# A change to a kernel

A Trainium2 kernel in Tile for eight cores. Each change is traced through the code before it is run; then its result is given, and at the end why.

## The inputs

From the reference program:

~~~python
D_MODEL = 1024
BATCH = 1
SEQ = 1024
DEPTH = 1
ATT_HEADS = 16
ATT_KV_HEADS = 4
ATT_GROUP = ATT_HEADS // ATT_KV_HEADS
ATT_HEAD_DIM = 64
WINDOW = 128
DN_HEADS = 8
DN_HEAD_DIM = 128
CONV_K = 4
CHUNK = 64
D_FF = 4 * D_MODEL
ATT_Q_W = ATT_HEADS * ATT_HEAD_DIM
ATT_KV_W = ATT_KV_HEADS * ATT_HEAD_DIM
DN_W = DN_HEADS * DN_HEAD_DIM
IN_SPLITS = (ATT_Q_W, ATT_KV_W, ATT_KV_W, DN_W, DN_W, DN_W, DN_W, DN_HEADS, DN_HEADS, D_MODEL, D_MODEL)
D_IN = ATT_Q_W + 2 * ATT_KV_W + 4 * DN_W + 2 * DN_HEADS + 2 * D_MODEL
ALPHA = (2 * DEPTH) ** 0.25
BETA_INIT = (8 * DEPTH) ** -0.25
LN_EPS = 1e-5
RMS_EPS = 1e-6
ADA_SCALE = 0.2
kernel_name = "hybrid_swa_sink_gdn_parallel_deepnorm_adaln"
_drawn_inputs = setup_float32
def setup_float32(seed: int = 0) -> dict:
    key = jax.random.key(0)
    ks = jax.random.split(key, 24)
    nrm = jax.random.normal
    L, D = DEPTH, D_MODEL
    dt = jnp.exp(jax.random.uniform(ks[8], (L, DN_HEADS), minval=np.log(1e-3), maxval=np.log(1e-1)))
    return {
        "x": nrm(ks[0], (BATCH, SEQ, D), jnp.float32),
        "c": nrm(ks[1], (BATCH, D), jnp.float32),
        "w_ada": nrm(ks[2], (L, D, 6 * D), jnp.float32) * (ADA_SCALE * D ** -0.5),
        "b_ada": nrm(ks[3], (L, 6 * D), jnp.float32) * 0.01,
        "w_in": nrm(ks[4], (L, D, D_IN), jnp.float32) * D ** -0.5,
        "conv_w": nrm(ks[5], (L, CONV_K, 3 * DN_W), jnp.float32) * CONV_K ** -0.5,
        "a_log": jnp.log(jax.random.uniform(ks[6], (L, DN_HEADS), minval=1.0, maxval=16.0)),
        "dt_bias": dt + jnp.log(-jnp.expm1(-dt)),
        "sinks": nrm(ks[7], (L, ATT_HEADS), jnp.float32),
        "dn_norm_w": 1.0 + 0.02 * nrm(ks[9], (L, DN_HEAD_DIM), jnp.float32),
        "w_oa": nrm(ks[10], (L, ATT_Q_W, D), jnp.float32) * ATT_Q_W ** -0.5,
        "w_ob": nrm(ks[11], (L, DN_W, D), jnp.float32) * DN_W ** -0.5,
        "w_out": nrm(ks[12], (L, D, D), jnp.float32) * (BETA_INIT * D ** -0.5),
        "ln1_g": 1.0 + 0.02 * nrm(ks[13], (L, D), jnp.float32),
        "ln1_b": 0.02 * nrm(ks[14], (L, D), jnp.float32),
        "w_ff1": nrm(ks[15], (L, D, D_FF), jnp.float32) * D ** -0.5,
        "b_ff1": 0.02 * nrm(ks[16], (L, D_FF), jnp.float32),
        "w_ff2": nrm(ks[17], (L, D_FF, D), jnp.float32) * (BETA_INIT * D_FF ** -0.5),
        "b_ff2": 0.02 * nrm(ks[18], (L, D), jnp.float32),
        "ln2_g": 1.0 + 0.02 * nrm(ks[19], (L, D), jnp.float32),
        "ln2_b": 0.02 * nrm(ks[20], (L, D), jnp.float32),
    }
def setup_float32(seed=0):
    import zlib
    import numpy as np
    out = dict(_drawn_inputs(seed))
    spreads = {}
    factors = {'b_ada': 4.918,
     'sinks': 200.0,
     'dn_norm_w': 24.949,
     'ln1_b': 2.77,
     'b_ff1': 4.669,
     'b_ff2': 4.067,
     'ln2_g': 22.849,
     'ln2_b': 23.695,
     'w_oa': 4.531,
     'ln1_g': 2.677}
    for name, (base, spread) in spreads.items():
        noise = np.random.default_rng([zlib.crc32(name.encode()), seed]).standard_normal(out[name].shape)
        drawn = base * np.exp(spread * noise) if base else spread * noise
        out[name] = __import__('jax').numpy.asarray(drawn.astype(out[name].dtype))
    for name, factor in factors.items():
        out[name] = (out[name] * factor).astype(out[name].dtype)
    return out
def setup_inputs():
    return {k: jnp.asarray(v).astype(jnp.bfloat16) for k, v in setup_float32(0).items()}
~~~

## The kernel

This version passes the check below. Parts that the changes do not touch are left out, as marked.

~~~python
import numpy as np
import ml_dtypes
from concourse import mybir
from concourse.replica_groups import get_cc_xor_peer_info
import concourse.bass as bass
import concourse.tile as tile
BF = mybir.dt.bfloat16
F32 = mybir.dt.float32
AF = mybir.ActivationFunctionType
ALU = mybir.AluOpType
AX = mybir.AxisListType
G = [list(range(8))]
ALPHA = 2.0 ** 0.25
P = 128
def input_shard_spec():
    a = ("core_a", "core_b", "hbm")
    return {
        "w_ada": (None, a, None),
        "c": (None, a),
        "sinks": (None, a),
        "a_log": (None, a),
        "dt_bias": (None, a),
    }
# ... lines 24 to 42 left out
def kernel(tc, ins, outs):
# ... lines 44 to 47 left out
    cst_dram = nc.inline_tensor(_constants(), name="cmats")
    def bc(ap, n):
        return ap.unsqueeze(2).to_broadcast([ap.shape[0], ap.shape[1], n])
    def bcm(ap, n):
        return ap.unsqueeze(1).to_broadcast([ap.shape[0], n, ap.shape[1]])
    def after(a, b, sync=True):
        cls = mybir.DependencyClass.Sync if sync else mybir.DependencyClass.NoSync
        tc.add_manual_dep(a.ins, b.ins.name, mybir.DependencyInfo(cls, mybir.DependencyReason.DATA), reason="order")
    cpool = tc.tile_pool(name="const", bufs=1)
    bpool = tc.tile_pool(name="big", bufs=1)
    ppool = tc.tile_pool(name="psum", bufs=1, space=bass.MemoryType.PSUM)
    with cpool as cp, bpool as bp, ppool as ps:
        def mm():
            return dict(tag="mm", bufs=2)
        def tr():
            return dict(tag="tr", bufs=2)
        def at():
            return dict(tag="at", bufs=2)
        K = 1024
        def big(shape, name, off, dt=BF):
            return bp.tile(list(shape), dt, name=name, offset=int(off * K))
# ... lines 69 to 72 left out
        xr = [big([P, 2, 1024], f"xr{b}", 33 + 4 * b) for b in range(4)]
# ... lines 74 to 78 left out
        cb = cp.tile([P, 1], BF, name="cb")
        pack = cp.tile([P, P], BF, name="pack")
        pack2 = cp.tile([P, P], BF, name="pack2")
        nc.vector.memset(pack[:], 0.0)
        nc.vector.memset(pack2[:], 0.0)
        with tc.manual_schedule(engines={mybir.EngineType.SP}):
# ... lines 85 to 89 left out
            def load_x(j):
                return nc.sync.dma_start(out=xr[j][:], in_=x[j * 256:(j + 1) * 256, :].rearrange("(b p) d -> p b d", p=P))
# ... lines 92 to 94 left out
            T_OFF = {"k": 2560, "q": 1536, "v": 3584, "a": 0}
            T_IDX = {"k": 0, "q": 1, "v": 2, "a": 3}
            def load_T(t):
                i = T_IDX[t]
                return nc.sync.dma_start(out=wT[:, :, i * P:(i + 1) * P], in_=winv[:, :, bass.ds(pid * P + T_OFF[t], P)])
            ident = cp.tile([P, P], BF, name="ident")
            ones = cp.tile([P, P], BF, name="ones")
# ... lines 102 to 105 left out
            mhalf = cp.tile([P, 16], F32, name="mhalf")
            nc.gpsimd.memset(mhalf[:], -0.5)
            cm = cp.tile([P, 1280], BF, name="cm")
            MASK = {l: cm[:, (l - 1) * 64:l * 64] for l in range(2, 6)}
# ... lines 110 to 112 left out
            cth = cp.tile([P, 1], F32, name="cth")
            cact = cp.tile([P, 1], BF, name="cact")
# ... lines 115 to 117 left out
            mod = cp.tile([P, 48], F32, name="mod")
            def mod_partial(t0, t1, nm):
                n = t1 - t0
                pm = ps.tile([P, n], F32, name="pm" + nm, **tr())
                for t in range(t0, t1):
                    nc.tensor.matmul(pm[:, t - t0:t - t0 + 1], lhsT=wada[:, t * P:(t + 1) * P], rhs=cact[:], start=True, stop=True)
                part = cp.tile([P, n], F32, name="modp" + nm)
                return part, nc.vector.tensor_copy(part[:], pm[:])
            def mod_reduce(t0, t1, nm, part):
                gat = cp.tile([P, 8, t1 - t0], F32, name="modg" + nm)
                with tc.collective(replica_groups=G, shared_outs=[gat[:]], sems=1) as cc:
                    inc = cc.remote_dma_broadcast_einops(gat[:], part[:], remote_sem=cc.sems[0], repeat="R p f -> S p R f")
                    cc.wait_inc(cc.sems[0], inc, acquire=[gat[:]])
                return nc.vector.tensor_reduce(mod[:, t0:t1], gat[:].rearrange("p r f -> p f r"), axis=AX.X, op=ALU.add)
            part, part_done = mod_partial(0, 16, "a")
            after(load_T("k"), part_done)
            mod_reduce(0, 16, "a", part)
            after(load_x(2), part_done)
            after(load_x(3), part_done)
            nc.sync.dma_start(out=wB[:, :, 128:144], in_=winv[:, :, 5632:5648])
            nc.sync.dma_start(out=wB[:, :, 0:64], in_=winv[:, :, bass.ds(kv * 64 + 1280, 64)])
            nc.sync.dma_start(out=wB[:, :, 64:128], in_=winv[:, :, bass.ds(kv * 64 + 1024, 64)])
            load_T("q")
            sml = cp.tile([P, 4], BF, name="sml")
            nc.sync.dma_start(out=sml[:, 0:1], in_=ins["a_log"][:, :].to_broadcast([P, 1]))
            nc.sync.dma_start(out=sml[:, 1:2], in_=ins["dt_bias"][:, :].to_broadcast([P, 1]))
            nc.sync.dma_start(out=sml[:, 2:4], in_=ins["sinks"][:, :].to_broadcast([P, 2]))
            nc.sync.dma_start(out=cm[:], in_=cst_dram[:, :])
            load_T("v")
            load_T("a")
            nc.sync.dma_start(out=wA[:], in_=winv[:, :, bass.ds(pid * P + 4608, P)])
            nc.sync.dma_start(out=pack2[0:8, :], in_=ins["ln1_g"][0].rearrange("(a b) -> a b", b=P))
            nc.sync.dma_start(out=pack2[8:16, :], in_=ins["ln1_b"][0].rearrange("(a b) -> a b", b=P))
            nc.sync.dma_start(out=pack2[16:48, :], in_=ins["b_ff1"][0].rearrange("(a b) -> a b", b=P))
            nc.sync.dma_start(out=pack2[48:49, :], in_=ins["dn_norm_w"][:, :])
            nc.sync.dma_start(out=wada[:, 2048:6144], in_=w_ada[:, 2048:6144])
            for i in (1,):
                last_load = nc.sync.dma_start(out=wg[i][:], in_=winv[:, :, 5648 + 512 * i:6160 + 512 * i])
        XT = (dict(tag="c0"), dict(tag="c1"), at(), at())
        def x_transposes(hf):
            tiles = []
            for kp in range(4):
                xt = ps.tile([P, 2, 512], BF, name=f"xt{hf}{kp}", **(XT[kp] if hf == 0 or kp > 1 else tr()))
                for b in range(4):
                    for kk in range(2):
                        k = 2 * kp + kk
                        nc.tensor.transpose(xt[:, kk, b * P:(b + 1) * P], xr[2 * hf + b // 2][:, b % 2, k * P:(k + 1) * P], ident[:])
                tiles.append(xt)
            return tiles
        packT = cp.tile([P, 60], F32, name="packT")
        pk = ps.tile([P, P], BF, name="pk", **tr())
        nc.tensor.transpose(pk[:], pack[:], ident[:])
        nc.vector.tensor_copy(packT[:], pk[:, 0:60])
        xts = x_transposes(0)
        mod1 = cp.tile([P, 8], F32, name="mod1")
        nc.vector.tensor_scalar(mod1[:], in0=packT[:, 20:28], scalar1=1.0, scalar2=None, op0=ALU.add)
        nc.vector.tensor_tensor(mod[:, 0:8], in0=mod[:, 0:8], in1=packT[:, 12:20], op=ALU.add)
        mod_done = nc.vector.tensor_tensor(mod[:, 8:16], in0=mod[:, 8:16], in1=mod1[:], op=ALU.add)
        def u_evac(hf, tiles):
            for k in range(8):
                src = tiles[k // 2][:, k % 2, :]
                dst = uT[:, k, hf * 512:(hf + 1) * 512]
                if k not in (1, 4, 6):
                    last = nc.vector.tensor_scalar(dst, in0=src, scalar1=mod[:, 8 + k:9 + k], scalar2=mod[:, k:k + 1], op0=ALU.mult, op1=ALU.add)
                else:
                    nc.scalar.activation(dst, src, AF.Identity, bias=mod[:, k:k + 1], scale=mod[:, 8 + k:9 + k])
            return last
        u_evac(0, xts)
        u_done = u_evac(1, x_transposes(1))
        def CW(t, j):
            return dgw[:, j * 3 + {"q": 0, "k": 1, "v": 2}[t], :]
        nc.gpsimd.tensor_tensor(out=dgw[:], in0=bcm(ident[:], 12), in1=bc(packT[:, 0:12], P), op=ALU.mult)
        gG = cp.tile([P, 2048], BF, name="gG")
        uTo = cp.tile([P, 8, P], BF, name="uTo")
        gt = {"g1": big([P, 1024], "gtg1", 26), "g2": cp.tile([P, 1024], BF, name="gtg2")}
        gt_rows = []
        obT = cp.tile([P, 8, P], BF, name="obT")
        oaT = cp.tile([P, 8, P], BF, name="oaT")
        with tc.tile_pool(name="ph1", bufs=1) as wp:
            EOFF = {"qz": 96, "kT2": 100, "hk": 120, "Kb": 122, "KbT": 124, "ATm": 124, "Kh": 126, "Moff": 128, "TTb00": 130, "TTb01": 131, "TTb10": 132, "TTb11": 133, "Mbd": 134, "vb": 61}
            def w2(name, shape=(P, 8, P)):
                if name in EOFF:
                    return big(shape, name, EOFF[name])
                return wp.tile(list(shape), BF, name=name, tag={"glhs": "gl", "dge": "gl", "sqk": "obr", "sqq": "obr"}.get(name, name))
# ... lines 202 to 206 left out
            def proj_T(t, hf):
                i = T_IDX[t]
                p = ps.tile([P, 512], F32, name=f"pj{t}{hf}", **mm())
                for k in range(8):
                    nc.tensor.matmul(p[:], lhsT=wT[:, k, i * P:(i + 1) * P], rhs=uT[:, k, hf * 512:(hf + 1) * 512], start=(k == 0), stop=(k == 7))
                return p
            def conv_silu(t):
                slot = {"k": 0, "q": 1, "v": 0}[t]
                if t == "k":
                    xc = big([P, 1027], "xc" + t, 106)
                else:
                    xc = wp.tile([P, 2048], BF, name="xc" + t, tag={"q": "AQ", "v": "XY"}[t])
                h = w2("h" + t, (P, 1024))
                nc.gpsimd.memset(xc[:, 0:3], 0.0)
                for hf in range(2):
                    p = proj_T(t, hf)
                    nc.scalar.activation(xc[:, 3 + hf * 512:3 + (hf + 1) * 512], p[:], AF.Copy)
                    y = ps.tile([P, 512], F32, name=f"y{t}{hf}", **(XT[hf] if t == "k" else mm()))
                    for j in range(4):
                        nc.tensor.matmul(y[:], lhsT=CW(t, j), rhs=xc[:, hf * 512 + j:hf * 512 + j + 512], start=(j == 0), stop=(j == 3))
                    s = slice(hf * 512, (hf + 1) * 512)
                    th = big([P, 512], f"th{t}{hf}", 33 + 4 * slot + 2 * hf, F32)
                    nc.scalar.activation(th[:], y[:], AF.Tanh, scale=0.5)
                    nc.vector.scalar_tensor_tensor(h[:, s], in0=th[:], scalar=1.0, in1=y[:], op0=ALU.add, op1=ALU.mult)
                return h
            def inv_norm(h, nm, mul):
                sq = w2("sq" + nm, (P, 1024))
                nc.vector.tensor_tensor(sq[:], in0=h[:], in1=h[:], op=ALU.mult)
                pss = ps.tile([P, 8], F32, name="ss" + nm, **tr())
                for n in range(8):
                    nc.tensor.matmul(pss[:, n:n + 1], lhsT=sq[:, n * P:(n + 1) * P], rhs=ones[:, 0:1], start=True, stop=True)
                r = wp.tile([P, 8], F32, name="r" + nm)
                nc.vector.tensor_scalar(r[:], in0=pss[:], scalar1=mul, scalar2=4e-6 * mul, op0=ALU.mult, op1=ALU.add)
                ri = wp.tile([P, 8], F32, name="ri" + nm)
                return ri, nc.gpsimd.tensor_tensor(out=ri[:], in0=r[:], in1=mhalf[:, 0:8], op=ALU.pow), r
            hk = conv_silu("k")
            rk, rk_done, _ = inv_norm(hk, "k", 1.0)
            Kh, Kb, nkbg = w2("Kh"), w2("Kb"), w2("nkbg")
            KhT, KbT = w2("KhT"), w2("KbT")
            kdI = wp.tile([P, 8, 256], BF, name="kdI")
            addT = wp.tile([P, 8, 256], BF, name="addT")
            H0, H1 = slice(0, 64), slice(64, 128)
            for q in range(2):
                Q = slice(4 * q, 4 * q + 4)
                pkr = ps.tile([P, 4, P], BF, name=f"pkr{q}", **tr())
                for i in range(4):
                    n = 4 * q + i
                    nc.tensor.transpose(pkr[:, i, :], hk[:, n * P:(n + 1) * P], ident[:])
                nc.vector.tensor_tensor(Kh[:, Q, :], in0=pkr[:], in1=bc(rk[:, Q], P), op=ALU.mult)
            for q in range(2):
                Q = slice(4 * q, 4 * q + 4)
                pt = ps.tile([P, 4, P], BF, name=f"pkTh{q}", **tr())
                for i in range(4):
                    nc.tensor.transpose(pt[:, i, :], Kh[:, 4 * q + i, :], ident[:])
                nc.scalar.activation(KhT[:, Q, :], pt[:], AF.Copy)
            vk = big([P, 8, 194], "vk", 102)
            nc.gpsimd.memset(vk[:, :, 64:66], 1.0)
            ba = wp.tile([P, 8, 16], F32, name="ba")
            for b0, nb in ((0, 3), (3, 3), (6, 2)):
                pb = ps.tile([P, 3, 144], F32, name=f"pb{b0}", **mm())
                for bi in range(nb):
                    b = b0 + bi
                    for k in range(8):
                        nc.tensor.matmul(pb[:, bi, :], lhsT=uT[:, k, b * P:(b + 1) * P], rhs=wB[:, k, :], start=(k == 0), stop=(k == 7))
                nc.vector.tensor_copy(ba[:, b0:b0 + nb, :], pb[:, 0:nb, 128:144])
                nc.vector.tensor_copy(vk[:, b0:b0 + nb, 0:132].rearrange("p b (t c) -> p b t c", t=2)[:, :, :, 0:64], pb[:, 0:nb, 0:128].rearrange("p b (t c) -> p b t c", t=2))
            nc.gpsimd.tensor_copy(vk[:, :, 130:194], vk[:, :, 66:130])
            smf = wp.tile([P, 4], F32, name="smf")
            after(nc.vector.tensor_copy(smf[:], sml[:]), u_done, sync=False)
            nsink = wp.tile([P, 2], F32, name="nsink")
            nc.vector.tensor_scalar(nsink[:], in0=smf[:, 2:4], scalar1=-1.0, scalar2=None, op0=ALU.mult)
            bsel = wp.tile([P, 8, 2], F32, name="bsel")
            nc.vector.tensor_copy(bsel[:, :, 0:1], ba[:, :, bass.ds(pid, 1)])
            nc.vector.tensor_copy(bsel[:, :, 1:2], ba[:, :, bass.ds(pid + 8, 1)])
            beta = wp.tile([P, 8], F32, name="beta")
            nc.scalar.activation(beta[:], bsel[:, :, 0], AF.Tanh, scale=0.5)
            nc.vector.tensor_scalar(beta[:], in0=beta[:], scalar1=1.0, scalar2=0.5, op0=ALU.add, op1=ALU.mult)
            ea = wp.tile([P, 1], F32, name="ea")
            nc.scalar.activation(ea[:], smf[:, 0:1], AF.Exp)
            sz = wp.tile([P, 8], F32, name="sz")
            az = wp.tile([P, 8], F32, name="az")
            nc.vector.tensor_scalar(sz[:], in0=bsel[:, :, 1], scalar1=smf[:, 1:2], scalar2=None, op0=ALU.add)
            nc.vector.scalar_tensor_tensor(az[:], in0=sz[:], scalar=-1.0, in1=sz[:], op0=ALU.mult, op1=ALU.min)
            nc.scalar.activation(az[:], az[:], AF.Exp)
            nc.scalar.activation(az[:], az[:], AF.Ln, bias=1.0)
            nc.vector.scalar_tensor_tensor(sz[:], in0=sz[:], scalar=0.0, in1=az[:], op0=ALU.max, op1=ALU.add)
            gb = wp.tile([P, 8], BF, name="gb")
            nc.vector.tensor_scalar(gb[:], in0=sz[:], scalar1=ea[:, 0:1], scalar2=-1.0, op0=ALU.mult, op1=ALU.mult)
            nb_ = wp.tile([P, 24], F32, name="nb_")
            nc.vector.tensor_scalar(nb_[:, 0:8], in0=beta[:], scalar1=-1.0, scalar2=None, op0=ALU.mult)
            nc.vector.tensor_scalar(nb_[:, 16:24], in0=beta[:], scalar1=0.5, scalar2=None, op0=ALU.mult)
            for q in range(2):
                Q = slice(4 * q, 4 * q + 4)
                nc.vector.tensor_tensor(Kb[:, Q, :], in0=Kh[:, Q, :], in1=bc(nb_[:, 4 * q:4 * q + 4], P), op=ALU.mult)
                pt = ps.tile([P, 4, P], BF, name=f"pkTb{q}", **tr())
                for i in range(4):
                    kb_last = nc.tensor.transpose(pt[:, i, :], Kb[:, 4 * q + i, :], ident[:])
                nc.scalar.activation(KbT[:, Q, :], pt[:], AF.Copy)
            pg = ps.tile([P, 16], F32, name="pg", **tr())
            after(nc.tensor.matmul(pg[:, 0:8], lhsT=triU, rhs=gb[:], start=True, stop=True), kb_last, sync=False)
            nc.tensor.matmul(pg[:, 8:16], lhsT=ones[:], rhs=gb[:], start=True, stop=True)
            gc = wp.tile([P, 24], F32, name="gc")
            nc.vector.tensor_copy(gc[:, 0:16], pg[:])
            nc.vector.tensor_tensor(gc[:, 16:24], in0=gc[:, 8:16], in1=gc[:, 0:8], op=ALU.subtract)
            eg = wp.tile([P, 24], F32, name="eg")
            nc.scalar.activation(eg[:], gc[:], AF.Exp)
            egb = wp.tile([P, 16], BF, name="egb")
# ... lines 314 to 316 left out
            DT = w2("DT")
            for q in range(2):
                pd = ps.tile([P, 4, P], F32, name=f"pd{q}", **tr())
# ... lines 320 to 324 left out
            for q in range(2):
                Q = slice(4 * q, 4 * q + 4)
                pM = ps.tile([P, 4, P], F32, name=f"pM{q}", **tr())
# ... lines 328 to 333 left out
            packT2 = cp.tile([P, 49], F32, name="packT2")
            pk2 = ps.tile([P, P], BF, name="pk2", **tr())
# ... lines 336 to 339 left out
            for nm, t0 in (("g1", 16), ("g2", 40)):
                gtb = wp.tile([P, 8], BF, name="gtb" + nm)
# ... lines 342 to 344 left out
                for q in range(2):
                    def emit(nm=nm, q=q, dg=dg):
                        pgt = ps.tile([P, 512], F32, name=f"pgt{nm}{q}", **mm())
                        nc.tensor.matmul(pgt[:], lhsT=ones[:], rhs=dg[:, 4 * q:4 * q + 4, :].rearrange("p a b -> p (a b)"), start=True, stop=True)
                        nc.scalar.activation(gt[nm][:, q * 512:(q + 1) * 512], pgt[:], AF.Identity, bias=1.0)
# ... lines 350 to 353 left out
            for q in range(2):
                Q = slice(4 * q, 4 * q + 4)
# ... lines 356 to 358 left out
                lp = ps.tile([P, 4, 64], F32, name=f"lp{q}", **tr())
                for i in range(4):
                    nc.tensor.matmul(lp[:, i, :], lhsT=Mbd[:, 4 * q + i, :], rhs=identc, start=True, stop=True)
                t = wp.tile([P, 4, 64], BF, name=f"A{q}", tag=f"Pe{q}", bufs=2)
                nc.vector.tensor_tensor(t[:], in0=lp[:], in1=bcm(mask4, 4), op=ALU.mult)
                A.append(t)
            for q in range(2):
                xp = ps.tile([P, 4, 64], F32, name=f"xp{q}", **tr())
# ... lines 367 to 370 left out
                X1 = wp.tile([P, 4, 64], BF, name=f"X1{q}", tag=f"Pe{q}", bufs=2)
                nc.scalar.activation(X1[:], xp[:], AF.Copy)
                a = ps.tile([P, 4, 64], F32, name=f"lt{q}", tag=f"c{q}")
# ... lines 374 to 377 left out
            for l in range(1, 6):
                for q in range(2):
                    Te = wp.tile([P, 4, 2, 64], BF, name=f"Te{l}{q}", tag=f"Te{q}", bufs=2)
                    nc.scalar.activation(Te[:], lt[q][:].unsqueeze(2).to_broadcast([P, 4, 2, 64]), AF.Copy)
                    W = ps.tile([P, 512], F32, name=f"W{l}{q}", **tr())
# ... lines 383 to 388 left out
                    Pe = wp.tile([P, 4, 64], BF, name=f"Pe{l}{q}", tag=f"Pe{q}", bufs=2)
# ... lines 390 to 398 left out
                    else:
                        Q = slice(4 * q, 4 * q + 4)
                        nc.gpsimd.tensor_copy(Tf[H0, Q, H0], Te[H0, :, 0, :])
                        nc.gpsimd.tensor_copy(Tf[H1, Q, H1], Te[H1, :, 0, :])
                        t6 = ps.tile([P, 4, 64], F32, name=f"t6{q}", **tr())
                        for i in range(4):
                            nc.tensor.matmul(t6[:, i, :], lhsT=TTe[:, i, :], rhs=Pe[:, i, :], start=True, stop=True)
                        nc.scalar.activation(Tf[H1, Q, H0], t6[H1, :, :], AF.Copy)
            for hf in range(2):
                p = proj_T("a", hf)
                for h in range(2):
                    nc.scalar.activation(qz[64 * h:64 * h + 64, h, hf * 512:(hf + 1) * 512], p[64 * h:64 * h + 64, :], AF.Copy, scale=-0.125)
            kT2 = w2("kT2", (P, 1024))
            pkt = ps.tile([P, 8, P], BF, name="pkt", **at())
            for n in range(8):
                nc.tensor.transpose(pkt[:, n, :], vk[:, n, 66:194], ident[:])
            nc.scalar.activation(kT2[:], pkt[:].rearrange("p a b -> p (a b)"), AF.Copy)
            oar = w2("oar", (P, 8, P))
            mx = wp.tile([P, 16], F32, name="mx")
            den = wp.tile([P, 16], F32, name="den")
            es = wp.tile([P, 16], F32, name="es")
            def oa_flush(q):
                poa = ps.tile([P, 4, P], BF, name=f"poa{q}", **at())
                for n in range(4 * q, 4 * q + 4):
                    nc.tensor.transpose(poa[:, n - 4 * q, :], oar[:, n, :], ident[:])
                nc.scalar.activation(oaT[:, 4 * q:4 * q + 4, :], poa[:], AF.Copy)
            def attend(n):
                w = 256 if n else 128
                k0 = (n - 1) * P if n else 0
                msk = cm[:, 768:1024] if n else cm[:, 896:1024]
                sc = ps.tile([P, 2, 256], F32, name=f"sc{n}", **at())
                sm = big([P, 2, 256], f"sm{n}", 106 + 2 * (n % 2), F32)
                pr = big([P, 2, 256], f"pr{n}", 110 + (n % 2))
                us = slice(2 * n, 2 * n + 2)
                for h in range(2):
                    u = 2 * n + h
                    nc.tensor.matmul(sc[:, h, 0:w], lhsT=qz[:, h, n * P:(n + 1) * P], rhs=kT2[:, k0:k0 + w], start=True, stop=True)
                    nc.vector.tensor_tensor_reduce(out=sm[:, h, 0:w], in0=sc[:, h, 0:w], in1=msk, scale=1.0, scalar=nsink[:, h:h + 1], op0=ALU.add, op1=ALU.min, accum_out=mx[:, u:u + 1])
                    nc.scalar.activation(pr[:, h, 0:w], sm[:, h, 0:w], AF.Exp, bias=mx[:, u:u + 1], scale=-1.0)
                nc.vector.tensor_tensor(es[:, us], in0=mx[:, us], in1=nsink[:], op=ALU.subtract)
                nc.scalar.activation(es[:, us], es[:, us], AF.Exp)
                nk = w // P
                pt = sc[:, 0, :].bitcast(BF).rearrange("p (a b) -> p a b", b=P)
                pv = sc[:, 1, 0:130].rearrange("p (h d) -> p h d", h=2)
                for h in range(2):
                    for kb in range(nk):
                        nc.tensor.transpose(pt[:, h * nk + kb, :], pr[:, h, kb * P:(kb + 1) * P], ident[:])
                pT = wp.tile([P, 4, P], BF, name="pT", tag="pT", bufs=2)
                nc.scalar.activation(pT[:, 0:2 * nk, :], pt[:, 0:2 * nk, :], AF.Copy)
                for h in range(2):
                    for kb in range(nk):
                        nc.tensor.matmul(pv[:, h, :], lhsT=pT[:, h * nk + kb, :], rhs=vk[:, k0 // P + kb, 0:65], start=(kb == 0), stop=(kb == nk - 1))
                nc.vector.tensor_tensor(den[:, us], in0=pv[:, :, 64], in1=es[:, us], op=ALU.add)
                nc.vector.reciprocal(den[:, us], den[:, us])
                nc.vector.tensor_tensor(oar[:, n, :].rearrange("p (h d) -> p h d", h=2), in0=pv[:, :, 0:64], in1=bc(den[:, us], 64), op=ALU.mult)
            hq = conv_silu("q")
            _, _, rq2 = inv_norm(hq, "q", 128.0)
            eq = wp.tile([P, 8], F32, name="eq")
            nc.vector.tensor_scalar(eq[:], in0=rq2[:], scalar1=128e-6, scalar2=None, op0=ALU.mult)
            attend(0)
            attend(1)
# ... lines 460 to 462 left out
            attend(4)
            nc.gpsimd.tensor_tensor(out=kdI[:, :, 0:P], in0=Kh[:], in1=bc(eg[:, 16:24], P), op=ALU.mult)
            nc.gpsimd.tensor_tensor(out=nkbg[:], in0=Kh[:], in1=bc(nb_[:, 8:16], P), op=ALU.mult)
            for q in range(2):
                pI = ps.tile([P, 4, P], F32, name=f"pI{q}", **mm())
# ... lines 468 to 471 left out
            zs = wp.tile([P, 8, P], BF, name="zs")
            for q in range(2):
                pA = ps.tile([P, 4, P], F32, name=f"pA{q}", tag=f"c{q}")
# ... lines 475 to 484 left out
            for q in range(2):
                pe = ps.tile([P, 4, P], F32, name=f"pe{q}", **mm())
                nc.tensor.matmul(pe[:], lhsT=ones[:], rhs=dge[:, 4 * q:4 * q + 4, :], start=True, stop=True)
                nc.vector.tensor_tensor(addT[:, 4 * q:4 * q + 4, P:256], in0=pe[:], in1=hq[:, q * 512:(q + 1) * 512].rearrange("p (n c) -> p n c", c=P), op=ALU.mult)
            pvr = ps.tile([P, 8, P], BF, name="pvr", **mm())
# ... lines 490 to 493 left out
            XY = wp.tile([P, 8, 256], BF, name="XY")
            AQ = wp.tile([P, 8, 256], BF, name="AQ")
            for j in range(4):
                px = ps.tile([P, 2, 256], F32, name=f"px{j}", **tr())
# ... lines 498 to 501 left out
                pa = ps.tile([P, 2, 256], F32, name=f"pa{j}", **mm())
# ... lines 503 to 508 left out
            obr = wp.tile([P, 8, P], BF, name="obr")
            po = []
            for q in range(2):
                t = ps.tile([P, 4, P], F32, name=f"po{q}", tag=f"c{q}")
                for i in range(4):
                    n = 4 * q + i
                    nc.tensor.matmul(t[:, i, :], lhsT=XY[:, n, P:256], rhs=vb[:, n, :], start=(i == 0), stop=False, skip_group_check=True)
                po.append(t)
            S = None
            for n in range(8):
                if n > 0:
                    nc.tensor.matmul(po[n // 4][:, n % 4, :], lhsT=AQ[:, n, P:256], rhs=S[:], start=False, stop=True, skip_group_check=True)
                if n < 7:
                    pS = ps.tile([P, P], F32, name=f"pS{n}", **tr())
# ... lines 523 to 525 left out
                    S = wp.tile([P, P], BF, name=f"S{n}", tag="S", bufs=2)
                    nc.scalar.activation(S[:], pS[:], AF.Copy)
            ms = wp.tile([P, 8], F32, name="ms")
            fo = wp.tile([P, 8], F32, name="fo")
            nwh = wp.tile([P, 1], F32, name="nwh")
            nc.vector.tensor_scalar(nwh[:], in0=packT2[:, 48:49], scalar1=0.5 * 128.0 ** 0.5, scalar2=None, op0=ALU.mult)
            junk = wp.tile([P, P], F32, name="junk")
            for n0, n1 in ((0, 4), (4, 6), (6, 8)):
                sl = slice(n0, n1)
                for n in range(n0, n1):
                    nc.scalar.activation(junk[:], po[n // 4][:, n % 4, :], AF.Square, accum_out=ms[:, n:n + 1])
                nc.vector.tensor_tensor(fo[:, sl], in0=ms[:, sl], in1=eq[:, sl], op=ALU.add)
                nc.gpsimd.tensor_tensor(out=fo[:, sl], in0=fo[:, sl], in1=mhalf[:, sl], op=ALU.pow)
                pob = ps.tile([P, n1 - n0, P], BF, name=f"pob{n0}", **tr())
                for n in range(n0, n1):
                    last_obr = nc.vector.scalar_tensor_tensor(obr[:, n, :], in0=po[n // 4][:, n % 4, :], scalar=fo[:, n:n + 1], in1=zs[:, n, :], op0=ALU.mult, op1=ALU.mult)
                for n in range(n0, n1):
                    nc.tensor.transpose(pob[:, n - n0, :], obr[:, n, :], ident[:])
                nc.scalar.activation(obT[:, sl, :], pob[:], AF.Copy, scale=nwh[:, 0:1])
            attend(6)
            attend(7)
            oa_flush(1)
            chain = [last_load]
            def ld(out, in_, hold=True):
                d = nc.sync.dma_start(out=out, in_=in_)
                after(d, chain[0], sync=False)
                chain[0] = d
                if hold:
                    tc.add_manual_dep(d.ins, getattr(trig, "ins", trig).name, mybir.DependencyInfo(mybir.DependencyClass.Sync, mybir.DependencyReason.DATA), reason="order")
            def load_w(w, nm, hold):
                v = ins[nm][0].rearrange("(k p) d -> p k d", p=P)
                for i in range(2):
                    ld(w[:, 4 * i:4 * i + 4, :], v[:, 4 * i:4 * i + 4, :], hold)
            wff1, wff2 = [None] * 8, [None] * 8
            w1v = ins["w_ff1"][0].rearrange("(k p) f -> p k f", p=P)
            w2v = ins["w_ff2"][0].rearrange("(k p) d -> p k d", p=P)
            def load_ff(kind, i, off, hold=True):
                nm = f"wff{kind}{i}"
                shape = [P, 8, 512] if kind == 1 else [P, 4, 1024]
                t = wp.tile(shape, BF, name=nm) if off is None else big(shape, nm, off)
                (wff1 if kind == 1 else wff2)[i] = t
                for h in range(2):
                    if kind == 1:
                        ld(t[:, 4 * h:4 * h + 4, :], w1v[:, 4 * h:4 * h + 4, i * 512:(i + 1) * 512], hold)
                    else:
                        ld(t[:, 2 * h:2 * h + 2, :], w2v[:, 4 * i + 2 * h:4 * i + 2 * h + 2, :], hold)
# ... lines 572 to 578 left out
            ld(wg[3][:], winv[:, :, 7184:7696], False)
            wout = big([P, 8, 1024], "wout", 0)
            load_w(wout, "w_out", False)
            xo = big([P, 1024], "xo", 59)
            ld(xo[:], x[bass.ds(pid * P, P), :], False)
            rows = {}
            def load_row(nm, off, hold):
                rows[nm] = big([P, 1024], "row_" + nm, off)
                ld(rows[nm][:], ins[nm][:, :].to_broadcast([P, 1024]), hold)
            load_row("b_ff2", 57, False)
            load_row("ln1_b", 24, False)
            load_row("ln1_g", 28, False)
            def gate(c, tag):
                pgg = ps.tile([P, 512], F32, name=f"pgg{c}", **tag)
                for k in range(8):
                    nc.tensor.matmul(pgg[:], lhsT=uTo[:, k, :], rhs=wg[c][:, k, :], start=(k == 0), stop=(k == 7))
                nc.scalar.activation(gG[:, c * 512:(c + 1) * 512], pgg[:], AF.Tanh, scale=0.5)
            gate(0, mm())
            gate(1, mm())
            for emit in gt_rows[:2]:
                emit()
            gate(2, mm())
            gate(3, mm())
            for emit in gt_rows[2:]:
                emit()
        oaG = cp.tile([P, 8, P], BF, name="oaG")
        obG = cp.tile([P, 8, P], BF, name="obG")
        pairs = ((oaT, oaG), (obT, obG))
        with tc.collective(replica_groups=G, shared_outs=[dst[:] for _, dst in pairs], sems=2) as cc:
            for i, (src, dst) in enumerate(pairs):
# ... lines 609 to 611 left out
        with tc.tile_pool(name="ph2", bufs=1, reuse_waits="tile") as wp:
            for kind, i, off in ((2, 1, None), (1, 2, None), (2, 2, 96), (1, 3, 104), (2, 3, 16), (1, 4, 33), (2, 4, 49), (1, 5, 112),
                                 (2, 5, 64), (1, 6, 72), (2, 6, 24), (1, 7, 80), (2, 7, 88)):
                load_ff(kind, i, off)
            for i, nm in enumerate(("ln2_g", "ln2_b")):
                load_row(nm, 2 * i, True)
            for k in range(8):
                eng = nc.gpsimd if k in (3, 7) else nc.vector
                after(eng.tensor_tensor(out=wout[:, k, :], in0=wout[:, k, :], in1=gt["g1"][:], op=ALU.mult), last_obr, sync=False)
            A2 = wp.tile([P, 8], F32, name="A2")
            B2 = wp.tile([P, 8], F32, name="B2")
            s2p = wp.tile([P, 8], F32, name="s2p")
            nc.vector.tensor_scalar(s2p[:], in0=mod[:, 32:40], scalar1=1.0, scalar2=None, op0=ALU.add)
            nc.vector.tensor_tensor(A2[:], in0=s2p[:], in1=packT2[:, 0:8], op=ALU.mult)
            nc.vector.tensor_tensor(B2[:], in0=s2p[:], in1=packT2[:, 8:16], op=ALU.mult)
            b2_done = nc.vector.tensor_tensor(B2[:], in0=B2[:], in1=mod[:, 24:32], op=ALU.add)
            def scale_ff2(i, anchor):
                for r in range(4):
                    d = (nc.gpsimd if r == 3 else nc.vector).tensor_tensor(out=wff2[i][:, r, :], in0=wff2[i][:, r, :], in1=gt["g2"][:], op=ALU.mult)
                    if r < 3:
                        after(d, anchor, sync=False)
            scale_ff2(0, b2_done)
            ta = wp.tile([P, 1024], BF, name="ta", tag="t0")
            tb = wp.tile([P, 1024], BF, name="tb", tag="t1")
            for q in range(2):
                for og, w, dst, go, tg in ((obG, wob, tb, 1024, mm), (oaG, woa, ta, 0, at)):
                    py = ps.tile([P, 512], F32, name=f"py{go}{q}", **tg())
                    for r in range(8):
                        nc.tensor.matmul(py[:], lhsT=og[:, r, :], rhs=w[:, r, q * 512:(q + 1) * 512], start=(r == 0), stop=(r == 7))
                    nc.vector.scalar_tensor_tensor(dst[:, q * 512:(q + 1) * 512], in0=gG[:, go + q * 512:go + (q + 1) * 512], scalar=1.0, in1=py[:], op0=ALU.add, op1=ALU.mult)
            bg = wp.tile([P, 1024], F32, name="bg")
            nc.gpsimd.tensor_tensor(out=bg[:], in0=gt["g2"][:], in1=rows["b_ff2"][:], op=ALU.mult)
            bg_done = nc.vector.scalar_tensor_tensor(bg[:], in0=rows["ln1_b"][:], scalar=ALPHA, in1=bg[:], op0=ALU.mult, op1=ALU.add)
            mT = wp.tile([P, 8, P], BF, name="mT", tag="t2")
            for q in range(2):
                s = slice(q * 512, (q + 1) * 512)
                pmt = ps.tile([P, 4, P], BF, name=f"pmt{q}", **tr())
# ... lines 649 to 654 left out
            r1 = wp.tile([P, 1024], F32, name="r1", tag="rr")
            BS = nc.vector.BN_STATS_DIM
            st = wp.tile([P, 2, BS], F32, name="st")
            def layer_norm_stats(mv, st):
                nc.vector.bn_aggr(mv[:, 0:2], st[:])
                nc.vector.tensor_scalar(mv[:, 2:3], in0=mv[:, 1:2], scalar1=1e-5, scalar2=None, op0=ALU.add)
                nc.gpsimd.tensor_tensor(out=mv[:, 2:3], in0=mv[:, 2:3], in1=mhalf[:, 0:1], op=ALU.pow)
            pw = [ps.tile([P, 512], F32, name=f"pw{q}", tag=f"c{q}") for q in range(2)]
# ... lines 663 to 666 left out
            warm = ps.tile([P, 512], F32, name="warm", **mm())
# ... lines 668 to 673 left out
            mv = wp.tile([P, 4], F32, name="mv")
            layer_norm_stats(mv, st)
            nrm = wp.tile([P, 1024], BF, name="nrm")
            u2T = wp.tile([P, 8, P], BF, name="u2T")
            for q in range(2):
                s = slice(q * 512, (q + 1) * 512)
                nc.vector.tensor_scalar(nrm[:, s], in0=r1[:, s], scalar1=mv[:, 0:1], scalar2=mv[:, 2:3], op0=ALU.subtract, op1=ALU.mult)
                pn = [ps.tile([P, 2, P], BF, name=f"pn{q}{e}", **tg()) for e, tg in ((0, tr), (1, at))]
# ... lines 682 to 690 left out
            pf = [ps.tile([P, 512], F32, name="pf0", tag="c0"), ps.tile([P, 256], F32, name="pf1", tag="c1"), ps.tile([P, 256], F32, name="pf2", **at())]
            bgb = wp.tile([P, 1024], BF, name="bgb")
# ... lines 693 to 695 left out
            for f4 in range(8):
                ph = ps.tile([P, 4, P], F32, name=f"ph{f4}", **(tr() if f4 % 2 else mm()))
# ... lines 698 to 700 left out
                if f4 % 2 == 0:
                    hT.append(wp.tile([P, 8, P], BF, name=f"hT{f4}", tag=f"t{f4 // 2}"))
                rl = wp.tile([P, 4, P], F32, name="rl", tag="rl", bufs=2)
# ... lines 704 to 715 left out
            for q in (1, 2):
                for ft in range(32):
                    if ft == 16:
                        nc.tensor.matmul(pf[q][:], lhsT=ident[:], rhs=bgb[:, 256 + 256 * q:512 + 256 * q], start=False, stop=False)
                    nc.tensor.matmul(pf[q][:], lhsT=hT[ft // 8][:, ft % 8, :], rhs=wff2[ft // 4][:, ft % 4, 256 + 256 * q:512 + 256 * q], start=(ft == 0), stop=(ft == 31))
            r2 = wp.tile([P, 1024], F32, name="r2", tag="rr")
            st2 = wp.tile([P, 4, BS], F32, name="st2")
# ... lines 723 to 725 left out
            mv2 = wp.tile([P, 4], F32, name="mv2")
            layer_norm_stats(mv2, st2)
            yo = cp.tile([P, 1024], BF, name="yo")
            yh = [slice(0, 512), slice(512, 1024)]
            h0, h1 = yh
            nc.vector.scalar_tensor_tensor(r2[:, h0], in0=pf[0][:], scalar=mv2[:, 0:1], in1=rows["ln2_g"][:, h0], op0=ALU.subtract, op1=ALU.mult)
            nc.vector.scalar_tensor_tensor(mv2[:, 3:4], in0=mv2[:, 0:1], scalar=-1.0, in1=mv2[:, 2:3], op0=ALU.mult, op1=ALU.mult)
            yt = wp.tile([P, 512], BF, name="yt")
            for q in (1, 2):
                nc.scalar.activation(yt[:, 256 * q - 256:256 * q], pf[q][:], AF.Identity, bias=mv2[:, 3:4], scale=mv2[:, 2:3])
            nc.vector.scalar_tensor_tensor(yo[:, h0], in0=r2[:, h0], scalar=mv2[:, 2:3], in1=rows["ln2_b"][:, h0], op0=ALU.mult, op1=ALU.add)
            nc.vector.tensor_tensor(yt[:], in0=yt[:], in1=rows["ln2_g"][:, h1], op=ALU.mult)
            nc.vector.tensor_tensor(yo[:, h1], in0=yt[:], in1=rows["ln2_b"][:, h1], op=ALU.add)
            yG = big([P, 8, 1024], "yG", 33)
            ov = outs[0][0].rearrange("(r p) d -> p r d", p=P)
            for r in range(1, 8):
                nc.gpsimd.memset(yG[:, r, :], 0.0)
            for h, s in enumerate(yh):
                (nc.sync if h else nc.scalar).dma_start(out=ov[:, 0, s], in_=yo[:, s])
            with tc.collective(replica_groups=G, shared_outs=[yG[:]], sems=4) as cc:
                for arm in tc.SwitchCoreId([mybir.EngineType.Pool]):
                    r = arm.logical % 8
                    if r:
                        to = get_cc_xor_peer_info(arm.logical, r, node_id_4=arm.node_id_4)
                        for h, s in enumerate(yh):
                            cc.remote_dma(yG[:, r, s], yo[:, s], remote_sem=cc.sems[2 * h + r // 4], pid=to.peer_pid, routing_id=to.peer_routing_id, dma_engine_mask=to.peer_dma_mask)
                    else:
                        cc.wait_entry_barrier(synchronizes=[yG[:]])
                        n = [bin(get_cc_xor_peer_info(arm.logical + d, d, node_id_4=arm.node_id_4).peer_dma_mask).count("1") for d in range(8)]
# ... lines 755 to 757 left out
            for s in yh:
                nc.sync.dma_start(out=ov[:, 1:4, s], in_=yG[:, 1:4, s])
                nc.scalar.dma_start(out=ov[:, 4:8, s], in_=yG[:, 4:8, s])
~~~

## The check

Each version is built for the chip and then run in the instruction-level simulator with its race detector on. The run must end, and the outputs must be finite and agree with the reference within bounds. A version can fail by a data race, a semaphore race, a deadlock, NaN or inf, wrong values, a read of memory that it has not written, or a refusal by the build. The simulator fills memory that was never written with NaN and refuses most reads of bytes that still belong to an earlier tile. Tile gives a tile its slot at its first write; tiles of one tag take their slots in the order in which the code first writes them, while other ready work may be reordered; a deadlock over slots is found when the kernel is built. The race detector takes semaphore waits and drains, with what follows from them, as order. Queue order serves between TensorE's matmuls and transposes, except in the row-tile case below; on another engine it does not order a compute instruction's write after an earlier compute instruction's read, whatever the distance. It also counts as data races, when nothing orders them, two engines on one PSUM bank and 32-partition quadrant, reads included; two matmuls from different row tiles of one tiling mode into one bank and quadrant; and two Pool instructions in which different Q7 cores both read or both write the same 16 partitions, the cores being counted from each operand's start partition. A wait on an engine's compute instruction covers its earlier compute instructions. Most reads of SBUF or PSUM bytes last written under another tensor's name are refused, padding included.

## Change 1, to the kernel above

~~~diff
--- before.py
+++ after.py
@@ -155,14 +155,10 @@
                 last_load = nc.sync.dma_start(out=wg[i][:], in_=winv[:, :, 5648 + 512 * i:6160 + 512 * i])
         XT = (dict(tag="c0"), dict(tag="c1"), at(), at())
         def x_transposes(hf):
-            tiles = []
-            for kp in range(4):
-                xt = ps.tile([P, 2, 512], BF, name=f"xt{hf}{kp}", **(XT[kp] if hf == 0 or kp > 1 else tr()))
-                for b in range(4):
-                    for kk in range(2):
-                        k = 2 * kp + kk
-                        nc.tensor.transpose(xt[:, kk, b * P:(b + 1) * P], xr[2 * hf + b // 2][:, b % 2, k * P:(k + 1) * P], ident[:])
-                tiles.append(xt)
+            tiles = [ps.tile([P, 2, 512], BF, name=f"xt{hf}{kp}", **(XT[kp] if hf == 0 or kp > 1 else tr())) for kp in range(4)]
+            for b in range(4):
+                for k in range(8):
+                    nc.tensor.transpose(tiles[k // 2][:, k % 2, b * P:(b + 1) * P], xr[2 * hf + b // 2][:, b % 2, k * P:(k + 1) * P], ident[:])
             return tiles
         packT = cp.tile([P, 60], F32, name="packT")
         pk = ps.tile([P, P], BF, name="pk", **tr())
@@ -183,7 +179,6 @@
                     nc.scalar.activation(dst, src, AF.Identity, bias=mod[:, k:k + 1], scale=mod[:, 8 + k:9 + k])
             return last
         u_evac(0, xts)
-        u_done = u_evac(1, x_transposes(1))
         def CW(t, j):
             return dgw[:, j * 3 + {"q": 0, "k": 1, "v": 2}[t], :]
         nc.gpsimd.tensor_tensor(out=dgw[:], in0=bcm(ident[:], 12), in1=bc(packT[:, 0:12], P), op=ALU.mult)
@@ -219,6 +214,8 @@
                 h = w2("h" + t, (P, 1024))
                 nc.gpsimd.memset(xc[:, 0:3], 0.0)
                 for hf in range(2):
+                    if t == "k" and hf == 1:
+                        u_done.append(u_evac(1, x_transposes(1)))
                     p = proj_T(t, hf)
                     nc.scalar.activation(xc[:, 3 + hf * 512:3 + (hf + 1) * 512], p[:], AF.Copy)
                     y = ps.tile([P, 512], F32, name=f"y{t}{hf}", **(XT[hf] if t == "k" else mm()))
@@ -239,6 +236,7 @@
                 nc.vector.tensor_scalar(r[:], in0=pss[:], scalar1=mul, scalar2=4e-6 * mul, op0=ALU.mult, op1=ALU.add)
                 ri = wp.tile([P, 8], F32, name="ri" + nm)
                 return ri, nc.gpsimd.tensor_tensor(out=ri[:], in0=r[:], in1=mhalf[:, 0:8], op=ALU.pow), r
+            u_done = []
             hk = conv_silu("k")
             rk, rk_done, _ = inv_norm(hk, "k", 1.0)
             Kh, Kb, nkbg = w2("Kh"), w2("Kb"), w2("nkbg")
@@ -272,7 +270,7 @@
                 nc.vector.tensor_copy(vk[:, b0:b0 + nb, 0:132].rearrange("p b (t c) -> p b t c", t=2)[:, :, :, 0:64], pb[:, 0:nb, 0:128].rearrange("p b (t c) -> p b t c", t=2))
             nc.gpsimd.tensor_copy(vk[:, :, 130:194], vk[:, :, 66:130])
             smf = wp.tile([P, 4], F32, name="smf")
-            after(nc.vector.tensor_copy(smf[:], sml[:]), u_done, sync=False)
+            after(nc.vector.tensor_copy(smf[:], sml[:]), u_done[0], sync=False)
             nsink = wp.tile([P, 2], F32, name="nsink")
             nc.vector.tensor_scalar(nsink[:], in0=smf[:, 2:4], scalar1=-1.0, scalar2=None, op0=ALU.mult)
             bsel = wp.tile([P, 8, 2], F32, name="bsel")
@@ -417,6 +415,7 @@
             mx = wp.tile([P, 16], F32, name="mx")
             den = wp.tile([P, 16], F32, name="den")
             es = wp.tile([P, 16], F32, name="es")
+            oar_done = [None]
             def oa_flush(q):
                 poa = ps.tile([P, 4, P], BF, name=f"poa{q}", **at())
                 for n in range(4 * q, 4 * q + 4):
@@ -450,7 +449,7 @@
                         nc.tensor.matmul(pv[:, h, :], lhsT=pT[:, h * nk + kb, :], rhs=vk[:, k0 // P + kb, 0:65], start=(kb == 0), stop=(kb == nk - 1))
                 nc.vector.tensor_tensor(den[:, us], in0=pv[:, :, 64], in1=es[:, us], op=ALU.add)
                 nc.vector.reciprocal(den[:, us], den[:, us])
-                nc.vector.tensor_tensor(oar[:, n, :].rearrange("p (h d) -> p h d", h=2), in0=pv[:, :, 0:64], in1=bc(den[:, us], 64), op=ALU.mult)
+                oar_done[0] = nc.vector.tensor_tensor(oar[:, n, :].rearrange("p (h d) -> p h d", h=2), in0=pv[:, :, 0:64], in1=bc(den[:, us], 64), op=ALU.mult)
             hq = conv_silu("q")
             _, _, rq2 = inv_norm(hq, "q", 128.0)
             eq = wp.tile([P, 8], F32, name="eq")
@@ -533,7 +532,7 @@
             for n0, n1 in ((0, 4), (4, 6), (6, 8)):
                 sl = slice(n0, n1)
                 for n in range(n0, n1):
-                    nc.scalar.activation(junk[:], po[n // 4][:, n % 4, :], AF.Square, accum_out=ms[:, n:n + 1])
+                    nc.vector.tensor_tensor_reduce(out=junk[:], in0=po[n // 4][:, n % 4, :], in1=po[n // 4][:, n % 4, :], scale=1.0, scalar=0.0, op0=ALU.mult, op1=ALU.add, accum_out=ms[:, n:n + 1])
                 nc.vector.tensor_tensor(fo[:, sl], in0=ms[:, sl], in1=eq[:, sl], op=ALU.add)
                 nc.gpsimd.tensor_tensor(out=fo[:, sl], in0=fo[:, sl], in1=mhalf[:, sl], op=ALU.pow)
                 pob = ps.tile([P, n1 - n0, P], BF, name=f"pob{n0}", **tr())
@@ -595,11 +594,9 @@
                 nc.scalar.activation(gG[:, c * 512:(c + 1) * 512], pgg[:], AF.Tanh, scale=0.5)
             gate(0, mm())
             gate(1, mm())
-            for emit in gt_rows[:2]:
-                emit()
             gate(2, mm())
             gate(3, mm())
-            for emit in gt_rows[2:]:
+            for emit in gt_rows:
                 emit()
         oaG = cp.tile([P, 8, P], BF, name="oaG")
         obG = cp.tile([P, 8, P], BF, name="obG")
@@ -617,7 +614,7 @@
                 load_row(nm, 2 * i, True)
             for k in range(8):
                 eng = nc.gpsimd if k in (3, 7) else nc.vector
-                after(eng.tensor_tensor(out=wout[:, k, :], in0=wout[:, k, :], in1=gt["g1"][:], op=ALU.mult), last_obr, sync=False)
+                after(eng.tensor_tensor(out=wout[:, k, :], in0=wout[:, k, :], in1=gt["g1"][:], op=ALU.mult), oar_done[0], sync=False)
             A2 = wp.tile([P, 8], F32, name="A2")
             B2 = wp.tile([P, 8], F32, name="B2")
             s2p = wp.tile([P, 8], F32, name="s2p")
@@ -734,8 +731,10 @@
             for q in (1, 2):
                 nc.scalar.activation(yt[:, 256 * q - 256:256 * q], pf[q][:], AF.Identity, bias=mv2[:, 3:4], scale=mv2[:, 2:3])
             nc.vector.scalar_tensor_tensor(yo[:, h0], in0=r2[:, h0], scalar=mv2[:, 2:3], in1=rows["ln2_b"][:, h0], op0=ALU.mult, op1=ALU.add)
-            nc.vector.tensor_tensor(yt[:], in0=yt[:], in1=rows["ln2_g"][:, h1], op=ALU.mult)
-            nc.vector.tensor_tensor(yo[:, h1], in0=yt[:], in1=rows["ln2_b"][:, h1], op=ALU.add)
+            for c in (0, 256):
+                d = slice(512 + c, 768 + c)
+                nc.vector.tensor_tensor(yt[:, c:c + 256], in0=yt[:, c:c + 256], in1=rows["ln2_g"][:, d], op=ALU.mult)
+                nc.vector.tensor_tensor(yo[:, d], in0=yt[:, c:c + 256], in1=rows["ln2_b"][:, d], op=ALU.add)
             yG = big([P, 8, 1024], "yG", 33)
             ov = outs[0][0].rearrange("(r p) d -> p r d", p=P)
             for r in range(1, 8):
~~~

### Trace

1. Hunks in order.
   - (a) `x_transposes` now takes four PSUM tiles at once and loops over `b` outside, `k` inside. Tags are c0, c1, at, at for hf=0 and tr, tr, at, at for hf=1.
   - (b) `u_evac(1, x_transposes(1))` moves into `conv_silu("k")` at hf=1. `u_done` becomes a list.
   - (c) The `smf` anchor reads `u_done[0]`.
   - (d) `oar_done[0]` records the last write of `oar`.
   - (e) The squares of `po` move from a ScalarE `Square` to a VectorE `tensor_tensor_reduce` into `junk` and `ms`.
   - (f) All `gt_rows` emit after the four gates, tag mm.
   - (g) The `wout` scaling is anchored on `oar_done[0]`.
   - (h) The final `yt`/`yo` half is done in two pieces of 256.

2. Do the four simultaneous tiles fit? Each `[P, 2, 512]` BF tile is 2 x 512 x 2 = 2048 bytes, one bank. For hf=0, c0 and c1 give one slot each and `at` gives two. For hf=1, `tr` gives two and `at` two. First writes happen at b=0: k=0 writes tile 0, k=2 tile 1, k=4 tile 2, k=6 tile 3. This is the order in which the tiles are declared. No tile waits for a later tile of its own set.

3. Is each transpose still the same one? Trip b=0, k=0 writes `tiles[0][:, 0, 0:128]` from `xr[0][:, 0, 0:128]`. For hf=1, b=2, k=5 gives `tiles[2][:, 1, 256:384]` from `xr[3][:, 0, 640:768]`. The last, b=3, k=7, gives `tiles[3][:, 1, 384:512]` from `xr[3][:, 1, 896:1024]`. With `k = 2*kp + kk` the old loop wrote the same 32 pieces. The permutation is complete and closes.

4. Does the moved `x_transposes(1)` still find its inputs? The trip hf=0 of `conv_silu("k")` writes `thk0` at 33 + 0 + 0 = 33 KiB, 512 x 4 = 2 KiB, so 33 to 35. `xr[0]` occupies 33 to 37, and its readers, the hf=0 transposes, come earlier in the code. `xr[2]` and `xr[3]` occupy 41 to 49. `xck` sits at 106 and `hk` at 120. None covers 41 to 49 before the transposes read it.

5. Does anything printed read the second half of `uT` too early? `proj_T("k", 0)` reads columns 0:512, written by `u_evac(0, xts)`. The move precedes `proj_T("k", 1)`, which reads 512:1024. `pb` and the other projections follow. `uTo` is filled on an omitted line, so its position cannot be examined and carries no weight here.

6. Could the slots form a cycle? The `at` order is xt02, xt03, xt12, xt13. The first two are freed by `u_evac(0)`, which needs only `mod` and the tiles. `yk0` takes c0 after xt00 is evacuated, and `yk1` takes c1 after xt01. `pjk0` uses mm and depends on half 0 alone. The `tr` tiles xt10 and xt11 wait for earlier `tr` tiles such as `pk`, which `packT` reads before. Every wait points backward.

7. `u_done = []` is bound before `hk = conv_silu("k")`, and the append occurs once, because the test is `t == "k" and hf == 1`. `u_done[0]` then exists before the `smf` line. The new anchor adds only a forward order.

8. Hunk (e): `in0=po[n // 4][:, n % 4, :], in1=po[n // 4][:, n % 4, :]`. `po` comes from `ps.tile([P, 4, P], F32, name=f"po{q}", tag=f"c{q}")`, the PSUM pool. Both tensor inputs are therefore PSUM. The Trainium skill, on its PSUM page, allows a VectorE instruction at most one tensor input from PSUM. It says that with two, trn2 takes the second as zeros and raises no error. The pointer-scalar exception does not apply, since `in1` is a full `[P, 128]` tensor and `scalar` is the immediate 0.0. In `attend`, by contrast, `in0=sc` is PSUM while `in1=msk` is in SBUF.

9. What follows for n=0? The product is po x 0 = 0 and the add starts from 0.0, so `ms[:, 0] = 0` instead of the sum of squares. The same holds for n=4 (from `po[1]`) and n=7. Then `fo = ms + eq` leaves only `eq = 128e-6 * rq2`. Raised by `mhalf` (-0.5), it becomes 1/sqrt(eq), too large. `rq2` is `r = pss*128 + 4e-6*128`, strictly positive, so `fo` stays finite.

10. Does the error reach the output? `obr = po * fo * zs`, then `obT` scaled by `nwh`, which carries `dn_norm_w` (drawn near 1, times 24.949). `obT` goes to `obG`, `tb`, the mix and both layer norms. The normalisation of the delta-rule branch is lost, with a factor differing per row and chunk. Layer norm does not undo such a factor, since the other branch is added to it.

11. Could the build stop this first? The Trainium skill states no refusal for two PSUM inputs, so a refusal is a possibility that the printed lines do not establish. Ordering in this hunk is sound: the `fo` add reads `ms` on the same engine through tracked tiles.

12. Hunk (f): `pgg0` to `pgg3`, then the `pgt` tiles, are taken in code order on the two mm slots, each freed by its ScalarE activation. `gt["g1"]` at 26 to 28 KiB lies between `ln1_b` (24 to 26) and `ln1_g` (28 to 30). It is first read by the `wout` scaling, after the emits. The place of `dg` is on omitted lines.

13. Hunks (d) and (g): after `attend(7)`, `oar_done[0]` is the n=7 write, earlier in the code than the `wout` products. No edge runs backward, and data edges on `wout` and `gt` remain.

14. Hunk (h): c=0 covers `yt[0:256]` with rows 512:768, and c=256 covers `yt[256:512]` with 768:1024. The ScalarE writes for q=1 and q=2 fill exactly these halves. `yo[:, h1]` is complete before `ov` and the remote sends read it.

15. Weighing: every move of order or slot closes as far as the printed lines show it. The double PSUM input in `tensor_tensor_reduce` is met on every schedule, and by the stated rule zeroes `ms`. Finite but wrong values are forecast, with a build refusal as the second possibility.

Verdict before the run: it gives wrong values (chance of passing: 30 in 100).

### Result

The version was refused by the build.

~~~text
AssertionError: custom_op TENSOR_TENSOR_REDUCE: in0 and in1 are both PSUM; copy one to SBUF first
~~~

## Trying a fix

Step 8 found this fault, and step 11 allowed for the refusal. The message's `in0` and `in1` are the two `po[n // 4][:, n % 4, :]` operands of the new `tensor_tensor_reduce`. One needs an SBUF copy; `obr[:, n, :]` is free until the later product overwrites it.

~~~diff
--- before.py
+++ after.py
@@ -533,5 +533,6 @@
                 sl = slice(n0, n1)
                 for n in range(n0, n1):
-                    nc.vector.tensor_tensor_reduce(out=junk[:], in0=po[n // 4][:, n % 4, :], in1=po[n // 4][:, n % 4, :], scale=1.0, scalar=0.0, op0=ALU.mult, op1=ALU.add, accum_out=ms[:, n:n + 1])
+                    nc.vector.tensor_copy(obr[:, n, :], po[n // 4][:, n % 4, :])
+                    nc.vector.tensor_tensor_reduce(out=junk[:], in0=po[n // 4][:, n % 4, :], in1=obr[:, n, :], scale=1.0, scalar=0.0, op0=ALU.mult, op1=ALU.add, accum_out=ms[:, n:n + 1])
                 nc.vector.tensor_tensor(fo[:, sl], in0=ms[:, sl], in1=eq[:, sl], op=ALU.add)
                 nc.gpsimd.tensor_tensor(out=fo[:, sl], in0=fo[:, sl], in1=mhalf[:, sl], op=ALU.pow)
~~~

`in0` stays fp32 in PSUM and `in1` becomes bf16 in SBUF, the pairing that `attend` already uses. No tile or byte is added. The copy rounds one factor of each square, a small error in a sum of 128 that the power -0.5 halves. `fo` orders the reduce before `obr` is overwritten. The remaining risks are the immediate `scalar=0.0` and a slot or race fault in the moved transposes, which the refusal may have hidden; both look small. Chance of passing: 82 in 100.

The patched version passed the check.

The run confirms that the operand pair was the fault and that no slot, race or value fault lay behind it under the check; the patched version was not run on a chip. The patch cures the fault and keeps the squares on VectorE. It costs one extra VectorE copy per chunk and gives up the fp32 precision of one factor of each square. The other hunks passed together, and none was tested alone.

## Why change 1 failed

A `tensor_tensor_reduce` may not take both tensor inputs from PSUM, and the build checks this from the operands. The Trainium skill's PSUM page gives the same limit for VectorE instructions and says that on trn2 the second input would be read as zeros without an error. Before the change, the ScalarE `Square` named `po[n // 4][:, n % 4, :]` once and summed through `accum_out`, so no pair of PSUM inputs arose.

On a chip. The build refuses this version, so no program exists and nothing reaches a chip.

The trace in hindsight. Step 8 found the right line and the right rule. Step 11 allowed for a refusal but left it as a mere possibility, and step 15 ranked wrong values first. Which memory each operand lies in is fixed when the kernel is traced: `po` comes from `ps`, so a builder can see the pair before anything runs. The check names "a refusal by the build" among the ways to fail, and the rule that step 8 quoted can be tested on the operands alone; that was reason to rank a refusal ahead of any value.

Steps 9 and 10 follow values that no run computed, because the build stopped first. The conclusions of steps 2 to 7 and 12 to 14 agree with the patched version, which keeps those changes and passed.

To carry over. A VectorE instruction may take at most one tensor input from PSUM. When an operation moves to VectorE and names two tensor inputs, or one tile twice as in a square, check which pool each comes from. The build refuses `tensor_tensor_reduce` with both inputs in PSUM; this run does not show whether it refuses other instructions that break the rule, so a refusal and wrong values both have to be weighed there.
